# A change to a kernel

A Trainium2 kernel in raw Bass. Each change is traced through the code before it is run; then its result is given, and at the end why.

## The inputs

From the reference program:

~~~python
D_MODEL = 1024
BATCH = 1
SEQ = 512
DEPTH = 1
HEAD_DIM = 64
RWKV_WIDTH = D_MODEL // 2
RWKV_HEADS = RWKV_WIDTH // HEAD_DIM
DECAY_LORA = 64
ICLR_LORA = 64
RWKV_GN_EPS = 64e-5
NSA_WIDTH = D_MODEL // 4
NSA_HEADS = NSA_WIDTH // HEAD_DIM
N_BRANCH = 3
CMP_BLOCK = 32
CMP_STRIDE = 16
SEL_BLOCK = 64
SEL_TOPK = 16
WINDOW = 512
MEM_LEN = 256
MEM_WIDTH = D_MODEL // 4
MEM_HEADS = 4
MEM_HEAD_DIM = MEM_WIDTH // MEM_HEADS
MIX_WIDTH = RWKV_WIDTH + NSA_WIDTH + MEM_WIDTH
ROPE_THETA = 500000.0
ROPE_DIM = HEAD_DIM // 4
Q_BLOCK = 128
NORM_EPS = 1e-6
NEG_INF = -1e30
FORCE_SCORE = 1e4
RWKV_SIZES = (RWKV_WIDTH, RWKV_WIDTH, RWKV_WIDTH, RWKV_WIDTH, DECAY_LORA, ICLR_LORA)
NSA_SIZES = (NSA_WIDTH, NSA_WIDTH, NSA_HEADS * N_BRANCH) + (HEAD_DIM,) * 6
MEM_SIZES = (MEM_WIDTH, MEM_WIDTH)
RWKV_COLS = sum(RWKV_SIZES)
NSA_COLS = sum(NSA_SIZES)
MEM_COLS = sum(MEM_SIZES)
IN_COLS = RWKV_COLS + NSA_COLS + MEM_COLS
DEPTH_2 = 2
N_MIXERS = 2
N_HGRN_LAYERS = DEPTH_2 // 2
def setup_inputs(seed=0):
    out = dict(first_inputs(seed))
    for name, value in second_inputs(seed + 1).items():
        if name != "x":
            out[name + "_2"] = value
    return out
def setup_inputs(seed=0):
    import zlib
    import numpy as np
    out = dict(_drawn_inputs(seed))
    spreads = {}
    factors = {'rwkv_w_up': 8.0,
     'rwkv_k_k': 4.885,
     'rwkv_k_a': 3.099,
     'rwkv_ln_w': 4.143,
     'rwkv_ln_b': 8.0,
     'nsa_gate_b': 6.118,
     'nsa_out_g': 4.246,
     'mem_norm_g': 2.758,
     'mem_out_g': 4.009,
     'att_g_cq_2': 8.0,
     'att_w_iq_2': 3.383,
     'att_g_ik_2': 8.0,
     'att_b_ik_2': 8.0,
     'hgrn_lb_logits_2': 4.644,
     'hgrn_g_norm_2': 8.0}
    for name, (base, spread) in spreads.items():
        noise = np.random.default_rng([zlib.crc32(name.encode()), seed]).standard_normal(out[name].shape)
        drawn = base * np.exp(spread * noise) if base else spread * noise
        out[name] = jnp.asarray(drawn.astype(out[name].dtype))
    for name, factor in factors.items():
        out[name] = (out[name] * factor).astype(out[name].dtype)
    return out
~~~

## The kernel

This version passes the check below. Parts that the changes do not touch are left out, as marked.

~~~python
from contextlib import ExitStack
import numpy as np
import concourse.bass as bass
from concourse import mybir
F32 = mybir.dt.float32
F32R = mybir.dt.float32r
I32 = mybir.dt.int32
ALU = mybir.AluOpType
ACT = mybir.ActivationFunctionType
AX = mybir.AxisListType
P = 128
T = 512
# ... lines 13 to 38 left out
    return plan, at
PLAN, SLABS = stream_plan()
VECS = {}
NVEC = 0
for _name, _n in (("norm_in_g", 8), ("mem_norm_g", 8), ("mu", 17), ("w0", 4), ("a0", 4), ("k_k", 4), ("k_a", 4),
                  ("r_k", 4), ("ln_w", 4), ("ln_b", 4), ("nsa_g", 2), ("mem_g", 2), ("final_g", 8), ("g_cq", 2),
                  ("g_ik", 1), ("b_ik", 1), ("lb0", 8), ("lb1", 8), ("g_norm", 1), ("ln_g", 32), ("ln_b2", 32),
                  ("inv_q", 1), ("inv_i", 1)):
    VECS[_name] = NVEC
    NVEC += _n
CONSTS = ("ident", "ones", "blk", "rot_q", "rot_i", "gmask", "dmask_u", "dmask_l", "omask_u", "causal", "pairmask", "pick")
CB = {n: i for i, n in enumerate(CONSTS)}
class Ctx:
    def __init__(self, nc, ctx, aps):
        self.nc, self.ctx, self.a = nc, ctx, aps
        self.stage_sems = []
        self.bank = [ctx.enter_context(nc.psum_tensor(f"bank{i}", [P, T], F32)) for i in range(8)]
        self.ring = self.sb("ring", [P, RING, KT, P])
        self.slab_ready = [nc.alloc_semaphore(f"slab_ready{i}") for i in range(RING)]
        self.slab_cast = nc.alloc_semaphore("slab_cast")
        self.slab_split = nc.alloc_semaphore("slab_split")
        self.slab_done = nc.alloc_semaphore("slab_done")
    def sb(self, name, shape, dt=F32):
        return self.ctx.enter_context(self.nc.sbuf_tensor(name, shape, dt))
# ... lines 63 to 69 stand in the diff
    def load_slabs(self, sp, first, last):
        def load(n, i, j):
            s = n % RING
            if n >= RING:
                sp.wait_ge(self.slab_split, i * RING + (n - RING + 1))
            sp.dma_start(self.ring[:, s, :, :].rearrange("p k c -> p (k c)"), self.a["wstream"][j, :, :])\
              .then_inc(self.slab_ready[s], 16)
        n = first
        while n < min(last, RING):
            load(n, 0, n)
            n += 1
        turns = (last - n) // RING
        if turns >= 2:
            with sp.Fori(0, turns) as i:
                for u in range(RING):
                    load(n + u, i, i * RING + (n + u))
            n += turns * RING
        for m in range(n, last):
            load(m, 0, m)
    def place_parts(self, tile, place=None, held=PARTS):
        flat = self.workr if place is None else place.rearrange("p a b -> p (a b)")
        self.parts = flat[:, tile * T:(tile + 4 * held) * T].rearrange("p (s a k c) -> p s a k c", s=held, a=2, k=KT)
        self.first, self.held = 0, held
        self.third = {}
# ... lines 94 to 185 left out
        c.h, c.y, c.big, c.work = (plain.enter_context(c.nc.sbuf_tensor(n, s, F32)) for n, s in shapes.items())
# ... lines 187 to 216 left out
def stage_in(c):
# ... lines 218 to 222 left out
    squares_m = wk(c, 7 * T, KT, M)
    mem = TileParts(c, "in_mem", memt, wkr(c, 7 * T, KT, M), wkr(c, 11 * T, KT, M))
    hp = TileParts(c, "in_h", c.x, c.hr, c.yr)
    c.place_parts(23)
    loaded, mem_loaded, consts, reset_in = c.sem("in_loaded"), c.sem("in_mem_loaded"), c.sem("in_consts"), c.sem("in_reset")
    squares, stats, roots, inverses = (c.sem(f"in_{n}") for n in ("squares", "stats", "roots", "inverses"))
    memh_ready, h_ready, mem_done, mem_out = (c.sem(f"in_{n}") for n in ("memh_ready", "h_ready", "mem_done", "mem_out"))
    gl_done, gl_out, scaled, omu_ready = (c.sem(f"in_{n}") for n in ("gl_done", "gl_out", "scaled", "omu_ready"))
    free = [c.sem(f"in_free{i}") for i in range(RING)]
    n_mem = PLAN["mem"]
    tables = 5
    ar, bk = rwkv_views(c)
    rkv = iclr = rwkv_rkv(c)
    n, excl, cum = (c.big[:, t:t + 4, :] for t in (17, 21, 25))
    tmp, inv = c.big[:, 29, :], c.big[:, 31, :]
    sig = [wk(c, (20 + m) * T, T) for m in range(3)] + [c.big[:, 30, :]]
    r, k, vv, wa = (c.big[:, t:t + 4, :] for t in (PR_R, PR_K, PR_V, PR_WA))
    sq_out, sums_made, root_out, inv_out, spread, n_out = (c.sem(f"rp_{x}") for x in
        ("sq_out", "sums_made", "root_out", "inv_out", "spread", "n_out"))
    tanh, up_made, up_out, summed, excl_out, exp_out, chain_s = (c.sem(f"rp_{x}") for x in
        ("tanh", "up_made", "up_out", "summed", "excl_out", "exp_out", "chain"))
    rk_out, rk_made, y_out = (c.sem(f"rp_{x}") for x in ("rk_out", "rk_made", "y_out"))
    sums_bank, up_banks, spread_banks, rk_banks = c.bank[7], c.bank[5:7], (c.bank[4], c.bank[7]), c.bank[5:7]
    chunks = lambda x: x.rearrange("p (c s) -> p c s", s=CH)
    def slab(i):
        return i if i < RW_HEAD else i + 4
    with nc.Block(no_gpsimd_drain=True) as block:
        @block.sync
        def _(sp):
            for i in range(KT // 2):
                sp.dma_start(c.x[:, 2 * i:2 * i + 2, :], a["xt"][:, 2 * i:2 * i + 2, :]).then_inc(x_loaded[i], 16)
            sp.dma_start(c.reset[:, :], a["reset"]).then_inc(reset_in, 16)
            c.load_slabs(sp, 0, PLAN["ns"] + RING)
        @block.scalar
        def _(act):
            for dst, src in ((c.vecs[:, :], a["vecs"]), (c.cst[:, :, :], a["cst"]), (c.wgl[:, :, :], a["wgl"]), (c.wup[:, :], a["wup"]),
                             (c.gateb[:, :], a["gateb"].to_broadcast([P, 12]))):
                act.dma_start(dst, src).then_inc(loaded, 16)
            act.dma_start(memt, a["memt"]).then_inc(mem_loaded, 16)
            for m in range(KT):
                norm.scalar_square(act, x_loaded, m)
            act.wait_ge(consts, 1)
            norm.scalar(act)
            for t in range(PARTS):
                c.cast_slab(act, t)
            for t in range(KT):
                act.wait_ge(h_ready, t + 1)
                hp.scalar(act, t)
            act.wait_ge(mem_loaded, 16)
            for t in range(KT):
                act.activation(squares_m[:, t, :], memt[:, t, :], ACT.Square).then_inc(squares, 1)
            act.wait_ge(omu_ready, 1)
            def tile_out(i):
# ... lines 276 to 328 left out
        def _(pool):
            for j, v in enumerate((EPS, 1e-5, 64e-5, float(np.pi / 2))):
# ... lines 331 to 548 left out
def stage_rwkv_chunks(c):
# ... lines 550 to 567 left out
    made_at = {key: i + 1 for i, key in enumerate(steps)}
    out_at, turn, before, held = {}, {}, {}, {}
# ... lines 570 to 584 left out
                                               ("products_made", "vector_out", "scalar_out", "pool_split", "pool_decay"))
    tables, half = c.sem("rc_tables"), c.sem("rc_state_half")
    gn_sq, gn_var, gn_root, gn_inv, gn_scaled, shifted = (c.sem(f"rc_gn_{n}") for n in
                                                          ("squares", "variance", "root", "inverse", "scaled", "bonus_shifted"))
    rkv = rwkv_rkv(c)
    squares, var, root, inv = wk(c, 13312, T), wk(c, 13824, 8), wk(c, 13832, 8), wk(c, 13840, 8)
    centre, centre_in = wk(c, 13952, P), c.sem("rc_centre")
    by_head = lambda x: x.rearrange("p (h d) -> p h d", d=HD)
    def bank(key):
        return c.bank[turn[key]]
    def need(eng, *key):
        e, n = out_at[key]
        eng.wait_ge(dve_out if e == "dve" else act_out, n)
    def need_made(eng, key):
        eng.wait_ge(made, made_at[key])
    def rows(ch):
        return HALVES[ch % 2]
    def heads(x, ch, h):
        return x[rows(ch), h * HD:(h + 1) * HD]
    def h8(x, ch):
        return x[rows(ch), :].rearrange("p (h t) -> p h t", h=8)
    def halves(key):
        return [bank(key)[HD * i:HD * i + HD, 0:4 * HD].rearrange("p (h t) -> p h t", h=4) for i in range(2)]
    def by_parity(x, at):
        v = x[at, :].rearrange("p (h t) -> p h t", h=8)
        return v[:, 0:8:2, :], v[:, 1:8:2, :]
    with nc.Block(no_gpsimd_drain=True) as block:
        @block.sync
        def _(sp):
            sp.dma_start(centre, c.a["centre"]).then_inc(centre_in, 16)
            for name, dst in nsa_tables(c).items():
                sp.dma_start(dst, c.a[name]).then_inc(tables, 16)
            c.load_slabs(sp, n_ns + RING, PLAN["out"] + RING)
            sp.wait_ge(tables, 16 * len(nsa_tables(c)))
        @block.tensor
        def _(pe):
            def room(*keys):
                for key in keys:
                    if before.get(key):
                        need(pe, *before[key])
            def each(*products):
                for h in range(8):
                    for (name, ch), lhs, rhs in products:
                        mm = pe.matmul(halves((name, ch))[h % 2][:, h // 2, :], heads(lhs, ch, h), heads(rhs, ch, h),
                                       start=True, stop=True)
                        if h == 7:
                            mm.then_inc(made, 1)
            def dense(j, p):
                n = n_ns + j
                if p == 0:
                    c.raw_wait(pe, n)
                    if j:
                        c.slab_done_wait(pe, n - 1)
                for k in (2 * p, 2 * p + 1):
# ... lines 639 to 789 left out
        def _(act):
# ... lines 791 to 814 left out
            for lv, level in enumerate(levels):
# ... lines 816 to 852 left out
        def _(dve):
# ... lines 854 to 917 left out
            for lv, level in enumerate(levels):
# ... lines 919 to 928 left out
class Attend:
# ... lines 930 to 952 left out
    def tensor_turn(self, pe, n):
# ... lines 954 to 972 left out
        if 0 <= n - self.SUM < len(units):
# ... lines 974 to 979 left out
            for x, (j, w) in enumerate(u.parts):
# ... lines 981 to 1019 left out
            den, inv = (x[:, i + 1 - self.group:i + 1] for x in (self.den, self.inv))
            if units[i].keep is not None:
                ch.link(dve.tensor_scalar(den, den, 1e-30, None, ALU.max))
            ch.link(dve.reciprocal(inv, den))
            dve.wait_ge(self.summed, i + 1)
            pv = self.c.bank[self.OUT[g % 2]][:, 0:self.group * HD].rearrange("p (h d) -> p h d", d=HD)
            self.finishes[g](dve, ch, pv, inv).then_inc(self.finished, 1)
    def turns(self):
        return range(len(self.units) + self.SUM)
NC = (T - 32) // 16 + 1
def nsa_padded(c):
    return wk(c, 14592, 2, 2, M), wk(c, 13568, 2, T)
def stage_middle(c):
    nc, a = c.nc, c.a
    tab = nsa_tables(c)
    cos, sin, pos, w1, w2k, w2v = (tab[n] for n in ("cosn", "sinn", "cpos", "cw1", "cw2k", "cw2v"))
    qr, ks, kw = wk(c, 0, 2, T), wk(c, 1024, T), wk(c, 1536, T)
    vs, vw = wk(c, 2048, QT, HD), wk(c, 2304, QT, HD)
    ub, hc = wk(c, 4608, 32, NC), wk(c, 12000, 2, NC)
    kc, vc = wk(c, 5856, 2, NC), wk(c, 5952, HD)
    km, odd = nsa_padded(c)
    padded, x_loaded, gated = c.sem("np_padded"), c.sem("np_x_loaded"), c.sem("np_gated")
    rot, cosd, sind, roped, dup, vt_made, vt_out = (c.sem(f"np_{n}") for n in
        ("rot", "cosd", "sind", "roped", "dup", "vt_made", "vt_out"))
    ub_out, h_made, h_out, kv_made = (c.sem(f"np_{n}") for n in ("ub_out", "h_made", "h_out", "kv_made"))
    pairs = [(c.big[0:HD, PN_S, :], ks[0:HD, :], HD), (c.big[0:HD, PN_W, :], kw[0:HD, :], HD),
             (c.big[:, PN_Q, :], qr[:, 0, :], P), (c.big[:, PN_Q + 1, :], qr[:, 1, :], P)]
    with nc.Block(no_gpsimd_drain=True) as block:
        @block.sync
        def _(sp):
            for i in range(KT // 2):
                sp.dma_start(c.x[:, 2 * i:2 * i + 2, :], a["xt"][:, 2 * i:2 * i + 2, :]).then_inc(x_loaded, 16)
            for i, x in enumerate((ks, kw)):
                sp.wait_ge(roped, 1 + i)
                sp.dma_start(odd[HD:P, i, :], x[0:HD, :]).then_inc(dup, 16)
            sp.wait_ge(dup, 32)
            sp.wait_ge(x_loaded, 16 * (KT // 2))
        @block.tensor
        def _(pe):
            for i, (src, _, n) in enumerate(pairs):
                pe.matmul(c.bank[4 + i][0:n, :], con(c, "rot_q")[0:n, 0:n], src, start=True, stop=True).then_inc(rot, 1)
            for i, t in enumerate((PN_S, PN_W)):
                for q in range(QT):
                    mm = pe.transpose(c.bank[2 + i][:, q * P:(q + 1) * P], c.big[:, t, q * P:(q + 1) * P], con(c, "ident"))
                mm.then_inc(vt_made, 1)
            pe.wait_ge(ub_out, 1)
            for l in range(32):
                for i, rows in enumerate(HALVES):
                    mm = pe.matmul(c.bank[i][0:HD, 0:NC], w1[rows, l, :], ub[rows, l, :], start=l == 0, stop=l == 31)
                    if l == 31:
                        mm.then_inc(h_made, 1)
            pe.wait_ge(h_out, 2)
            pe.matmul(c.bank[0][:, 64:64 + NC], w2k, hc[0:HD, 0, :], start=True, stop=True).then_inc(kv_made, 1)
            pe.matmul(c.bank[1][0:NC, 64:128], hc[0:HD, 1, :], w2v, start=True, stop=True).then_inc(kv_made, 1)
        @block.scalar
        def _(act):
            for g in range(4):
                act.activation(c.big[:, PR_G + g, :], c.big[:, PR_G + g, :], ACT.Silu).then_inc(gated, 1)
            for i, v in enumerate((vs, vw)):
# ... lines 1079 to 1087 left out
            for i, half in enumerate(HALVES):
# ... lines 1089 to 1092 left out
        def _(pool):
# ... lines 1094 to 1098 left out
            for i, half in enumerate(HALVES):
# ... lines 1100 to 1107 left out
        def _(dve):
# ... lines 1109 to 1113 left out
            for i, (src, dst, n) in enumerate(pairs):
# ... lines 1115 to 1123 left out
def stage_nsa(c):
# ... lines 1125 to 1139 left out
            ch.link(dve.tensor_tensor(g, inv, c.gate[:, q, :].rearrange("p (h b) -> p h b", b=3)[:, :, b], ALU.mult))
            if b == 0:
                return dve.tensor_tensor(dst, pv, spread(g), ALU.mult)
            ch.link(dve.tensor_tensor(tmp, pv, spread(g), ALU.mult))
            return dve.tensor_tensor(dst, dst, tmp, ALU.add)
        return finish
    def plain(q):
        def finish(dve, ch, pv, inv):
            return dve.tensor_tensor(out[:, q, 4:8, :], pv, spread(inv), ALU.mult)
        return finish
    for q in range(QT):
        cols, keys = slice(q * P, (q + 1) * P), (q + 1) * P
        causal = c.maskf[:, (QT - 1 - q) * P:T]
        sel, win = ((x[:, 0:keys], odd[:, i, 0:keys]) for i, x in enumerate((ks, kw)))
        units += [Unit(c.big[:, PN_Q + h // 2, cols], kc[:, h % 2, :], NC, cmask[:, 0, q, :], [vc[0:NC, :]], keep=cmask[:, 1, q, :])
                  for h in range(4)]
        units += [Unit(qr[:, h // 2, cols], sel[h % 2], keys, causal, [vs[:, j, :] for j in range(q + 1)]) for h in range(4)]
        units += [Unit(c.big[:, PM_Q + h // 2, cols], km[:, h % 2, h // 2, :], M, c.maskf[:, 0:M],
                       [c.vm[:, j, h * HD:(h + 1) * HD] for j in range(2)]) for h in range(4)]
        units += [Unit(qr[:, h // 2, cols], win[h % 2], keys, causal, [vw[:, j, :] for j in range(q + 1)]) for h in range(4)]
        finishes += [gated(q, 0), gated(q, 1), plain(q), gated(q, 2)]
    head, tail = OutHead(c), OutTail(c, out)
    def aside(pe, n):
        head.tensor(pe, n)
        tail.tensor(pe, at, n)
    fill = {n: 12 if n == 0 else 1 for n in range(len(units)) if n == 0 or head.turn_of(n + Attend.TURN) is None}
    at = Attend(c, "na", units, 8576, 4, finishes, fill, (3, 4), aside)
    with nc.Block(no_gpsimd_drain=True) as block:
        @block.sync
        def _(sp):
            c.load_slabs(sp, PLAN["out"] + RING, PLAN["out"] + MIX_TILES)
        @block.tensor
        def _(pe):
            for n in at.turns():
                at.tensor_turn(pe, n)
            tail.dense(pe, at, 0)
            tail.turn_last(pe, at)
            tail.dense(pe, at, 1)
        @block.scalar
        def _(act):
            head.scalar(act, None)
            for n in at.turns():
                at.scalar_turn(act, n)
                head.scalar(act, n)
                tail.scalar(act, n)
            tail.scalar_last(act)
        @block.vector
        def _(dve):
            head.vector(dve, None)
            for n in at.turns():
                at.vector_turn(dve, n)
                head.vector(dve, n)
                tail.vector(dve, at, n)
            tail.vector_last(dve, at)
class OutTail:
# ... lines 1195 to 1421 left out
class Norm:
# ... lines 1423 to 1471 left out
    def tensor(self, pe, added):
# ... lines 1473 to 1489 left out
        for j, row in enumerate((4, 5)[:2 if self.kind == "ln" else 1]):
# ... lines 1491 to 1605 left out
        return self.c.hr[:, k, :], self.c.yr[:, k, :]
    def wait_banks(self, pe):
        pe.wait_ge(self.normed, KT)
def dsa_parts(c):
    return 22, None
DSA_THIRD = 24
def ffn_apart(gu):
    return {gu: 8, gu + 1: 12, gu + 4: 8, gu + 5: 12}
def hgrn_apart(n0):
    return {n0: 0, n0 + 1: 4, n0 + 2: 16 + 4 * ((n0 + 3) % HG_HELD), n0 + 3: 16 + 4 * ((n0 + 4) % HG_HELD), n0 + 4: 12}
def ffn_parts(c):
    return 24, c.bigr[:, :, :]
def stage_project(c, tag, slab, alpha, norm, next_parts, src=None, begun=0, parts=(1,)):
    nc = c.nc
    added = c.sem(f"{tag}_added")
    ahead = slab + KT
    raw = Raw(c, tag, ahead, *norm[1:], wkr(c, T, KT, T), wkr(c, 12 * T, KT, T))
    norm = Norm(c, tag, c.big, 10, *norm, raw=raw)
    c.norm = norm
    def here():
        c.place_parts(*parts)
        c.place_apart(ffn_apart(ahead))
    here()
    yp = parts_of(c, f"{tag}_y", c.y if src is None else src)
    def after():
        c.place_parts(*next_parts(c))
        return ahead
    with nc.Block(no_gpsimd_drain=True) as block:
        @block.sync
        def _(sp):
            c.load_slabs(sp, slab + RING, slab + KT + RING)
        @block.tensor
        def _(pe):
            for m in range(2 if begun == KT else 0, KT):
                c.slab_wait(pe, slab + m)
                for k in range(begun if m < 2 else 0, KT):
                    if m == 0 and not begun:
                        yp.wait(pe, k)
                    if m == KT - 1:
                        if k == KT - 2:
                            norm.early_values(pe, added)
                        elif k == KT - 1:
                            norm.early_squares(pe)
                    mm = product(pe, c.bank[m][:, :], c.slab_parts(slab + m, k), yp.tile(k), k == 0, k == KT - 1)
                    if m == KT - 2:
                        if k == 0:
                            pe.wait_ge(added, 3)
                        raw.columns(pe, k)
                mm.then_inc(c.slab_done, 1)
            norm.tensor(pe, added)
        @block.scalar
        def _(act):
            act.preload_act_table(ACT.Sqrt)
            if not begun:
                open_dense(c, yp, slab, act=act)
# ... lines 1661 to 1665 left out
        @block.gpsimd
        def _(pool):
            norm.pool(pool)
        @block.vector
        def _(dve):
            if not begun:
                open_dense(c, yp, slab, dve=dve)
            for m in range(KT):
                c.split_slab(dve, slab + m + PARTS)
                if m:
                    raw.vector(dve, m - 1)
                c.slab_done_wait(dve, slab + m)
                dve.scalar_tensor_tensor(c.x[:, m, :], c.x[:, m, :], alpha, c.bank[m][:, :], ALU.mult, ALU.add).then_inc(added, 1)
                norm.vector_add(dve, added, m)
            norm.vector(dve, after())
def stage_out(c):
    tag, half = "out", KT // 2
    slab, slabs = PLAN["out"] + half, MIX_TILES // 2
    added, made = c.sem("out_added"), c.sem("out_made")
    norm = Norm(c, tag, c.big[:, 8:16, :], 10, "rms", ("final_g", 0), None, 0)
    c.place_parts(0, c.bigr)
    here = c.parts
    c.norm = norm
    def next_stage():
        c.place_parts(*dsa_parts(c))
        c.place_apart({slab + slabs + 2: DSA_THIRD})
        return slab + slabs
    with c.nc.Block(no_gpsimd_drain=True) as block:
        @block.sync
        def _(sp):
            c.load_slabs(sp, slab + slabs, slab + slabs + RING)
        @block.tensor
        def _(pe):
            for m in range(KT):
                n = slab + m // 2
                c.slab_wait(pe, n)
                cols = slice(OutTail.DONE if m < 2 else 0, T)
                for k in range(half):
                    mm = product(pe, c.bank[m][:, cols], c.slab_parts(n, m % 2 * half + k),
                                 (c.hr[:, half + k, cols], c.yr[:, half + k, cols]), k == 0, k == half - 1)
                mm.then_inc(c.slab_done if m % 2 else made, 1)
            norm.tensor(pe, added)
        @block.scalar
        def _(act):
            act.preload_act_table(ACT.Sqrt)
            for m in range(KT):
                if m % 2 == 0 and m // 2 + PARTS < slabs:
                    c.cast_slab(act, slab + m // 2 + PARTS)
                norm.scalar_square(act, added, m)
            norm.scalar(act, next_stage())
            c.parts = here
        @block.gpsimd
        def _(pool):
            norm.pool(pool)
        @block.vector
# ... lines 1721 to 1757 left out
def stage_ffn(c, layer):
# ... lines 1759 to 1761 left out
    added, silu_out, prod_out, cast_out, hidden_out = (c.sem(f"{tag}_{n}") for n in
        ("added", "silu_out", "prod_out", "hidden_cast", "hidden_out"))
    xp = Apply(c, f"{tag}x", opened=[wk(c, (29 + u) * T, T) for u in range(2)])
    g, b = ("ln_g", (2 * layer + 1) * KT), ("ln_b2", (2 * layer + 1) * KT)
    raw = None if layer else Raw(c, tag, dn + FT, g, b, c.yr, c.hr)
    norm = Norm(c, tag, c.h if layer else c.big[:, 22:24, :], 27, "ln", g, b, raw=raw)
    silu, prod = wk(c, T, 2, T), wk(c, 3 * T, 2, T)
    hid, hid_lo = c.bigr, wkr(c, 5 * T, FT, T)
    c.norm = norm
    def here():
        c.place_parts(*ffn_parts(c))
        c.place_apart(ffn_apart(gu))
    def onward():
        c.place_apart({} if layer else hgrn_apart(dn + FT))
    here()
    down_made = c.sem(f"{tag}_down_made")
    gates = None if layer else ForgetGates(c)
    down_end = [((m + 1) * FT - 1) // KT for m in range(KT)]
    down_bank = lambda m: c.bank[(m + 4) % 8][:, :]
    last = SLABS if layer else dn + FT + RING
    def after():
        if layer:
            return None
        c.place_parts(*hgrn_parts(c))
        c.place_apart(hgrn_apart(dn + FT))
        return dn + FT
    with nc.Block(no_gpsimd_drain=True) as block:
        @block.sync
        def _(sp):
            c.load_slabs(sp, gu + RING, last)
        @block.tensor
        def _(pe):
            def gate_up(u, i):
                c.slab_wait(pe, gu + u, i)
                for k in range(KT):
                    mm = product(pe, c.bank[u % 4][:, :], c.slab_parts(gu + u, k), xp.tile(k), k == 0, k == KT - 1)
                mm.then_inc(c.slab_done, 1)
            xp.raw_products(pe)
            stream_pair(c, pe, gu + 2, xp, c.bank[2:4])
            for u in range(4, 8):
                if u < 6:
                    xp.opened_copied_wait(pe, u - 4)
                else:
                    pe.wait_ge(prod_out, 2)
                gate_up(u, 0)
            onward()
            with pe.Fori(2, FT // 2) as i:
                for u in range(4):
                    pe.wait_ge(prod_out, i * 2 - 1 if u < 2 else i * 2)
                    gate_up(u, i)
            for n in range(KT * FT):
                m, j = n // FT, n % FT
                if n % KT == 0:
# ... lines 1815 to 1901 left out
            low(0, 0)
            multiplied(0, 1)
            low(0, 1)
            onward()
            with dve.Fori(1, FT // 2) as i:
                turn(i)
            if gates:
                gates.vector(dve)
            made = 0
            for s in range(FT):
                if s + PARTS < FT or raw:
                    c.split_slab(dve, dn + s + PARTS)
                if s in down_end:
                    m = down_end.index(s)
                    if raw and m:
                        raw.vector(dve, m - 1)
                    if (m + 1) * FT % KT == 0:
                        c.slab_done_wait(dve, dn + s)
                    else:
                        made += 1
                        dve.wait_ge(down_made, made)
                    dve.scalar_tensor_tensor(c.x[:, m, :], c.x[:, m, :], ALPHA, down_bank(m), ALU.mult, ALU.add).then_inc(added, 1)
                    norm.vector_add(dve, added, m)
            norm.vector(dve, after())
def stage_store(c, out):
    stored = c.sem("stored")
    x = Apply(c, "st", parts=False)
    with c.nc.Block(no_gpsimd_drain=True) as block:
        @block.sync
        def _(sp):
            for k in range(KT):
                sp.wait_ge(x.final, k + 1)
                sp.dma_start(out[:, k, :], c.x[:, k, :]).then_inc(stored, 16)
            sp.wait_ge(stored, KT * 16)
        @block.scalar
        def _(act):
            x.scalar(act)
        @block.vector
        def _(dve):
            x.vector(dve)
IH = 8
TOPK = T // 4
CODY = (6.28125, float(2 * np.pi - 6.28125))
UQ_BANK = (2, 3, 0, 1)
ROUND = 12582912.0
def dsa_views(c):
    v = {}
    v["q"], v["qi"] = c.big[:, 0:8, :], c.big[:, 8:16, :]
    v["kv"] = (c.big[:, 16:18, :], c.big[:, 19:21, :])
    v["ki"], v["cq"], v["k"], v["v"] = c.big[:, 18, :], c.big[:, 19:21, :], c.big[:, 21, :], c.big[:, 22, :]
    v["vt"] = c.big[:, 23, :].rearrange("p (q d) -> p q d", q=QT)
    v["mask"] = c.big[:, 24:28, :]
    v["wi"] = wk(c, 15800, QT, IH)
    return v
def stage_dsa_in(c):
# ... lines 1957 to 1959 left out
    sem = lambda n: c.sem(f"di_{n}")
    loaded, tab, sins, free, chain, chain_a = sem("loaded"), sem("tab"), sem("sins"), sem("free"), sem("chain"), sem("chain_a")
    raw_out, sq_made, sq_out, root_out, normed, kin = (sem(n) for n in ("raw_out", "sq_made", "sq_out", "root_out", "normed", "kin"))
    q_made, q_out, rot_made, cosd, roped, dup, misc, wi_made = (sem(n) for n in
        ("q_made", "q_out", "rot_made", "cosd", "roped", "dup", "misc", "wi_made"))
    zeroed = sem("zeroed")
    kroped, misc2, kin_c, kin_s = sem("kroped"), sem("misc2"), sem("kin_centred"), sem("kin_scaled")
    k_rot, v_turned, cq_sums, cq_spread, ki_mean, ki_sums, ki_spread, ki_rot = (sem(n) for n in
        ("k_rot", "v_turned", "cq_sums", "cq_spread", "ki_mean", "ki_sums", "ki_spread", "ki_rot"))
    cq_inv, ki_inv = sem("cq_inv"), sem("ki_inv")
    cosi, sini = wk(c, 0, T), wk(c, T, T)
    ang, posi = wk(c, 2 * T, 2, T), c.work[:, 4 * T:5 * T].bitcast(I32)
    tmp = wk(c, 5 * T, 4, T)
    raw = wk(c, 9 * T, 4, T)
    sinq = wk(c, 13 * T, 3, T)
    sq = wk(c, 16 * T, 3, T)
    wwi = wk(c, 19 * T, KT, IH)
    tables = ((c.cos[:, :], c.sin[:, :], "inv_q"), (cosi, sini, "inv_i"))
    kdst = wk(c, 20 * T, T)
    cq_st, ki_st = (tmp[:, 0, 8 * i:8 * i + 8].rearrange("p (a q) -> p a q", a=2) for i in range(2))
    KI_COS = 6
    def cos_of(n):
        return n + 2 if n < KI_COS else n + 3
    c.place_parts(*dsa_parts(c))
    c.place_apart({n0 + 2: DSA_THIRD})
    xp = Apply(c, "dx")
    cqp = TileParts(c, "di_cq", v["cq"], c.bigr[:, 28:30, :], c.bigr[:, 30:32, :])
    with nc.Block(no_gpsimd_drain=True) as block:
        @block.sync
        def _(sp):
            sp.dma_start(posi, a["pos"].to_broadcast([P, T])).then_inc(loaded, 16)
            sp.dma_start(wwi, a["wwi"]).then_inc(loaded, 16)
            c.load_slabs(sp, n0 + RING, nu + 4 + RING)
            sp.wait_ge(kroped, 1)
            sp.wait_ge(zeroed, 2)
            for j in range(2):
                for i, half in enumerate(HALVES):
                    sp.dma_start(v["kv"][i][half, j, :], kdst[HALVES[j], :]).then_inc(dup, 16)
            sp.wait_ge(dup, 64)
        @block.tensor
        def _(pe):
            one = con(c, "ones")[:, 0:1]
            def column_sums(bank, x, first, last):
                for q in range(QT):
                    for half in HALVES:
                        mm = pe.matmul(bank[half, q:q + 1], x[:, q * P:(q + 1) * P][:, half], one, start=first and q == 0,
                                       stop=last, skip_group_check=True)
                return mm
            def spread_rows(bank, row):
                for q in range(QT):
                    mm = pe.matmul(bank[:, q * P:(q + 1) * P], row[:, q:q + 1].to_broadcast([P, P]), con(c, "ident"),
                                   start=True, stop=True)
                return mm
            def gate_weights(k):
                for q in range(QT):
# ... lines 2015 to 2095 left out
        def _(act):
# ... lines 2097 to 2104 left out
            for i, (co, si, _) in enumerate(tables):
# ... lines 2106 to 2162 left out
        def _(dve):
# ... lines 2164 to 2166 left out
            for i, (co, si, inv) in enumerate(tables):
# ... lines 2168 to 2281 left out
def stage_dsa(c):
    nc = c.nc
    v = dsa_views(c)
    sem = lambda n: c.sem(f"ix_{n}")
    made, relu_out, taken, chain = sem("made"), sem("relu_out"), sem("taken"), sem("chain")
    relu = wk(c, 0, 3, T)
    score = wk(c, 3 * T, 3, T)
    best = wk(c, 6 * T, 8)
    late = (1, 2, 3)
    items = [(q, h) for q in late for h in range(IH)]
    twice, beside_end = 4, 12
    beside = lambda n: range(IH + 2 * n, IH + 2 * n + 2) if n < twice else range(IH + twice + n, IH + twice + n + 1) if n < beside_end else ()
    item_bank = lambda n: c.bank[n % 4] if n < IH else c.bank[5 if n % 2 else 7]
    early, late_out = c.big[:, 28:32, :].rearrange("p a b -> p (a b)"), wk(c, 18 * T, 4 * T)
    out = [x.rearrange("p (q h d) -> p q h d", q=2, d=HD)[:, q, :, :] for x in (early, late_out) for q in range(2)]
    begin = Begin(c, out)
    units, finishes = [], []
    def plain(q, kvh):
        def finish(dve, ch, pv, inv):
            return dve.tensor_tensor(out[q][:, 8 * kvh:8 * kvh + 8, :], pv, inv.unsqueeze(2).to_broadcast([P, 8, HD]), ALU.mult)
        return finish
    for q in (0, *late):
        keys = (q + 1) * P
        for h in range(16):
            kvh = h // 8
            units.append(Unit(v["q"][:, h // 2, q * P:keys], v["kv"][h % 2][:, kvh, 0:keys], keys, v["mask"][:, q, 0:keys],
                              [v["vt"][:, j, kvh * HD:(kvh + 1) * HD] for j in range(q + 1)]))
        finishes += [plain(q, 0), plain(q, 1)]
    fill = {n: 1 if n > 16 else 2 for n in range(4, len(units)) if begin.group_of(n + Attend.TURN, 0) is None}
    at = Attend(c, "da", units, 8 * T, 8, finishes, fill, (3, 4), lambda pe, n: begin.tensor(pe, at, n))
    with nc.Block(no_gpsimd_drain=True) as block:
        @block.tensor
        def _(pe):
            def item(n, free):
                q, h = items[n]
                if free > 0:
                    pe.wait_ge(relu_out, free)
                pe.matmul(item_bank(n)[:, 0:(q + 1) * P], v["qi"][:, h, q * P:(q + 1) * P], v["ki"][:, 0:(q + 1) * P],
                          start=True, stop=True).then_inc(made, 1)
            for n in range(IH):
                item(n, n - 3)
                warm(c, pe, c.bank[4], 1)
            pe.wait_ge(relu_out, IH)
            for n in at.turns():
                for x in beside(n):
                    item(x, x - 1 if x >= IH + 2 else 0)
                if n == beside_end:
                    pe.wait_ge(relu_out, len(items))
                at.tensor_turn(pe, n)
            begin.dense(pe, at, 0)
            begin.turn(pe, at, len(finishes) - 1)
            begin.dense(pe, at, 1)
        @block.scalar
        def _(act):
            def item(n):
                q, _ = items[n]
                act.wait_ge(made, n + 1)
                if n >= 3:
# ... lines 2340 to 2401 left out
def stage_hgrn(c):
# ... lines 2403 to 2407 left out
    qe_out, qc_out, ke_out, ki_out, at_out, state_out, y_out, sq_out = (sem(n) for n in
        ("qe_out", "qc_out", "ke_out", "ki_out", "at_out", "state_out", "y_out", "sq_out"))
    vt_made, kt_made, a_made, u_made, o_made, sum_made, spread, v_out, kt_out, root, small, tile_out = (sem(n) for n in
        ("vt_made", "kt_made", "a_made", "u_made", "o_made", "sum_made", "spread", "v_out", "kt_out", "root", "small", "tile_out"))
    scaled, high_out, low_out = sem("scaled"), sem("high_out"), sem("low_out")
    spread_banks = c.bank[2:5]
    early, late = slice(0, QT * (HG - 1)), slice(QT * (HG - 1), QT * HG)
    ahead = HG_TILES + 2
    two = lambda at: [wk(c, at + T * i, T) for i in range(2)]
    b, eb, qe, ke, qc, vt, kt, at, sq = (two(2 * T * i) for i in range(9))
    sb = [wk(c, 18 * T + i * 2 * T, NCH, P) for i in range(2)]
    floor, gain = forget_rows(c)
    st = wk(c, 22 * T + 128, 4, 4 * HG)
    ki = [wk(c, (23 + 4 * i) * T, 4, NSUB, P) for i in range(2)]
    q, fg, vv, sg = ([c.big[:, 2 * i + j, :] for j in range(2)] for i in range(4))
    y = c.big[:, 8:16, :]
    diff = c.big[:, 28:32, :].rearrange("p a b -> p (a b)").rearrange("p (x y z) -> p x y z", x=4, y=NSUB)
    vt_bank, kt_bank, a_bank, u_banks, o_bank = c.bank[2], c.bank[3], c.bank[4], c.bank[5:7], c.bank[7]
    sums = c.bank[6][:, 3 * P:3 * P + 4 * HG]
    chunks = lambda x: x.rearrange("p (c s) -> p c s", s=CH)
    subs = lambda x: x.rearrange("p (c s) -> p c s", s=SUB)
    c.place_parts(*hgrn_parts(c))
    c.place_apart(hgrn_apart(n0))
    xp = Apply(c, "hx", opened=[fg[0], vv[0]], shared=True)
    made = lambda u: c.bank[u + 3 if u in (2, 3) else u % 2]
    def by_sub(x, i):
        return x[:, :, i, :].rearrange("p a (e s) -> p a e s", e=2)[:, :, :, 0:SUB * (i + 1)]
    with nc.Block(no_gpsimd_drain=True) as block:
        @block.sync
        def _(sp):
            sp.dma_start(c.cos[:, :], c.a["reset"]).then_inc(c.reset_in, 16)
            c.load_slabs(sp, n0 + RING, n0 + HG_TILES + RING)
            sp.wait_ge(c.reset_in, 16)
        @block.tensor
        def _(pe):
            def dense(u, ks=range(KT)):
                if ks[0] == 0:
                    c.slab_wait(pe, n0 + u)
                    if u < 6:
                        xp.opened_copied_wait(pe, u - 4)
                    else:
                        pe.wait_ge(tile_out, u - 1)
                for k in ks:
                    mm = product(pe, made(u)[:, :], c.slab_parts(n0 + u, k), xp.tile(k), k == 0, k == KT - 1)
                if k == KT - 1:
                    mm.then_inc(c.slab_done, 1)
            def spread_head(h):
                pe.wait_ge(small, 1 if h < HG - 1 else 2)
                if h >= 3:
                    pe.wait_ge(scaled, h - 2)
                else:
                    pe.wait_ge((v_out, kt_out, at_out)[h], HG)
                for t in range(QT):
                    mm = pe.matmul(spread_banks[h % 3][:, t * P:(t + 1) * P], st[:, 2, QT * h + t:QT * h + t + 1].to_broadcast([P, P]),
# ... lines 2462 to 2755 left out
            means(late, HG)
            scale(3)
            low(2)
            inverse(late, 4)
            for h in range(4, HG):
                scale(h)
                low(h - 1)
            low(HG - 1)
def program(nc, aps, out):
    with ExitStack() as ctx:
        c = Ctx(nc, ctx, aps)
        alloc(c)
        stages = (
            lambda: stage_in(c),
            lambda: stage_rwkv_chunks(c),
            lambda: stage_middle(c),
            lambda: stage_nsa(c),
            lambda: stage_out(c),
            lambda: stage_dsa_in(c),
            lambda: stage_dsa(c),
            lambda: stage_project(c, "wo", PLAN["wo"], ALPHA, ("ln", ("ln_g", 0), ("ln_b2", 0)), ffn_parts, begun=KT // 2, parts=dsa_parts(c)),
            lambda: stage_ffn(c, 0),
            lambda: stage_hgrn(c),
            lambda: stage_project(c, "ho", PLAN["ho"], ALPHA, ("ln", ("ln_g", 2 * KT), ("ln_b2", 2 * KT)), ffn_parts, begun=KT, parts=hgrn_parts(c)),
# ... lines 2780 to 2788 stand in the diff
def _vecs(i):
    def col(v):
        return np.asarray(v, np.float32).reshape(-1, P).T
    inv_q = np.float32(500000.0) ** (-np.arange(8, dtype=np.float32) / np.float32(8))
    inv_i = np.float32(500000.0) ** (-np.arange(0, 32, 2, dtype=np.float32) / np.float32(32))
    vq = np.zeros((P, 1), np.float32)
    vi = np.zeros((P, 1), np.float32)
    for h in (0, 64):
        vq[h:h + 8, 0] = vq[h + 8:h + 16, 0] = inv_q
    vi[0:16, 0] = vi[16:32, 0] = inv_i
    parts = [("norm_in_g", i["norm_in_g"]), ("mem_norm_g", i["mem_norm_g"]), ("mu", i["rwkv_mu"]), ("w0", i["rwkv_w0"]),
             ("a0", i["rwkv_a0"]), ("k_k", i["rwkv_k_k"]), ("k_a", i["rwkv_k_a"]), ("r_k", i["rwkv_r_k"]),
             ("ln_w", i["rwkv_ln_w"]), ("ln_b", i["rwkv_ln_b"]), ("nsa_g", i["nsa_out_g"]), ("mem_g", i["mem_out_g"]),
             ("final_g", i["norm_final_g"]), ("g_cq", i["att_g_cq_2"]), ("g_ik", i["att_g_ik_2"]),
             ("b_ik", i["att_b_ik_2"]), ("lb0", i["hgrn_lb_logits_2"][0]), ("lb1", i["hgrn_lb_logits_2"][1]),
             ("g_norm", i["hgrn_g_norm_2"]), ("ln_g", i["ln_g_2"]), ("ln_b2", i["ln_b_2"])]
    return np.concatenate([col(v) for _, v in parts] + [vq, vi], axis=1)
def _consts():
    z = {n: np.zeros((P, P), np.float32) for n in CONSTS}
    r = np.arange(P)
    z["ident"][r, r] = 1
    z["ones"][:] = 1
    z["blk"][:] = (r[:, None] // HD == r[None, :] // HD)
    for h in (0, 64):
# ... lines 2813 to 2908 left out
~~~

## The check

Each version is built for the chip and then run in the instruction-level simulator with its race detector on. The run must end, and the outputs must be finite and agree with the reference within bounds. A version can fail by a data race, a semaphore race, a deadlock, NaN or inf, wrong values, a read of memory that it has not written, or a refusal by the build. The simulator fills memory that was never written with NaN and refuses most reads of bytes that still belong to an earlier tile.

## Change 1, to the kernel above

~~~diff
--- before.py
+++ after.py
@@ -63,7 +63,7 @@
     def sem(self, name):
         self.stage_sems.append(self.nc.alloc_semaphore(name))
         return self.stage_sems[-1]
-    def end_stage(self):
+    def clear_semaphores(self):
         self.nc.clear_and_free_semaphores(self.stage_sems)
         self.nc.all_engine_barrier()
         self.stage_sems = []
@@ -2780,9 +2780,11 @@
             lambda: stage_ffn(c, 1),
             lambda: stage_store(c, out),
         )
-        for stage in stages:
+        clear_behind = (3, 7, 10, len(stages) - 1)
+        for n, stage in enumerate(stages):
             stage()
-            c.end_stage()
+            if n in clear_behind:
+                c.clear_semaphores()
 def _tiles(w, kt=KT):
     n = w.shape[1] // P
     return w.reshape(kt, P, n, P).transpose(2, 1, 0, 3)
~~~

### Trace

1. The diff, in order.
   - Hunk 1 renames `end_stage` to `clear_semaphores`. The body is unchanged: `clear_and_free_semaphores(self.stage_sems)`, `all_engine_barrier()`, `self.stage_sems = []`.
   - Hunk 2 adds `clear_behind = (3, 7, 10, len(stages) - 1)` and an enumerated loop that clears only behind those indices. It touches every semaphore made by `c.sem`, and one barrier per skipped boundary. No tile, bank or shape changes.

2. Which stages form a group? The tuple counts: 0 in, 1 rwkv_chunks, 2 middle, 3 nsa, 4 out, 5 dsa_in, 6 dsa, 7 `wo`, 8 ffn 0, 9 hgrn, 10 `ho`, 11 ffn 1, 12 store. `len(stages) - 1` is 12. The groups are {0..3}, {4..7}, {8..10}, {11, 12}. Nine of the thirteen boundaries lose the clear and its barrier, and the last group is still cleared.

3. Does any later stage count on a zero that is no longer made? `c.sem` calls `alloc_semaphore` each time and appends the result. A semaphore not freed is still held, so the next stage receives a different one. Stage 4 has `added = c.sem("out_added")` and stage 7 has `c.sem(f"{tag}_added")` with tag `wo`, so `dve... .then_inc(added, 1)` in stage 4 leaves its count on another semaphore. In stage 7, `pe.wait_ge(added, 3)` starts from a fresh one. Recycled indices come only from groups that were cleared. Stage-local counts still begin at zero.

4. What of counters that live through stages? `slab_ready`, `slab_cast`, `slab_split` and `slab_done` come from `nc.alloc_semaphore` in `Ctx.__init__` and never enter `stage_sems`. Waits such as `sp.wait_ge(self.slab_split, i * RING + (n - RING + 1))` already use global slab numbers. Neither version clears them between stages.

5. Does the missing `all_engine_barrier()` leave memory of two stages unordered? An example is stage 1, where DVE and ACT write the `c.big` tiles, and stage 2, where `pe.matmul(c.bank[4 + i]..., src)` reads `c.big[:, PN_Q, :]` with no semaphore in front of it.
   - If the removed barrier were the only order, this would race on SBUF and on the banks.
   - In the old body, the clear stands before that barrier. A clear issued while another engine could still sit at `wait_ge(added, 3)` would itself be a semaphore race, so order must come before the clear.
   - Each stage body is one `with nc.Block(no_gpsimd_drain=True)`, whose exit joins the engines; the keyword names only the GpSimd drain as left out. The second barrier kept the next stage from using a semaphore before its clear had finished. With no clear, that need is gone.

6. Are DMAs in flight at a boundary covered? Stage 2 ends with `sp.wait_ge(dup, 32)` and `sp.wait_ge(x_loaded, 16 * (KT // 2))`; stage 1 ends with `sp.wait_ge(tables, ...)`; stage 5 with `sp.wait_ge(dup, 64)`; stage 9 with `sp.wait_ge(c.reset_in, 16)`. Slab loads that run on use `slab_ready`, which consumers wait for. The removed barrier waited for no DMA semaphore, so nothing is lost here.

7. Does the count fit? The Trainium skill gives 256 hardware semaphores per NeuronCore, of which some are reserved. Printed names in stage 0: 4 + 4 + 4 + 4, then `free` with RING entries, 6 + 7 + 3 of `rp_`, and the `x_loaded` set. Stage 1 prints about 15 and stage 2 prints 14. Group 2's stage 5 prints 6 + 6 + 8 + 1 + 4 + 8 + 2 = 35, stage 6 has 4, and stages 4 and 7 have 3 direct ones. Stage 9 prints 8 + 12 + 3. The helper classes `Norm`, `Raw`, `Apply`, `Attend`, `OutHead`, `OutTail` and `Begin` add further ones in left-out lines. With around ten each, the largest group lands near 130 to 160. An exact total cannot be formed, but the printed part leaves room.

8. Could two semaphores now bear one name? Printed prefixes inside a group differ: `in_`, `rp_`, `rc_`, `np_`, `na`; then `out`, `di_`, `dx`, `ix_`, `da`, `wo`; then the ffn tag, `hx`, `ho`. The prefixes of `Begin` and `ForgetGates` stand in lines left out, so no clash is shown.

9. Weighing. The riskiest point is stage 2's unguarded read of `c.big` after stage 1. It is closed by the Block exit, which already had to order the engines ahead of the old clear. Semaphore exhaustion is the remaining possibility, and the printed counts speak against it. The forecast is that the version runs to the end with the same values.

Verdict before the run: it passes the check (chance of passing: 84 in 100).

### Result

The version failed with a data race.

~~~text
RaceCondition: Single-core race (core 0)
READ(work) without proper synchronization with prior op WRITE(work) which is Pool instruction #28, but this READ is only synchronized with Pool instructions through #27.
Prior Instruction I-382 :  PL TensorTensor wait:S[rp_exp_out]>=3 out=[dt.float32@work_set+64:[[15872, 128], [128, 8], [1, 64]]] in=[dt.float32@big_set:[[16384, 128], [1, 512]], dt.float32@work_set+10240:[[15872, 128], [1, 512]]] op=AluOpType.mult 
Current Instruction I-1415 :  PE Matmult out=[dt.float32@bank0_set:[[512, 64], [1, 128]]] in=[dt.float32@work_set:[[15872, 64], [1, 128]], dt.float32@work_set+4096:[[15872, 64], [1, 64]]] start_tensor_calc=True stop_tensor_calc=True tile_size=(64, 64) tile_position=(0, 0) 
~~~

## Trying a fix

The earlier access is a Pool TensorTensor, instruction #28, which waits on `rp_exp_out` (stage 0) and writes `work` from offset 64: eight runs of 64, 128 apart. The PE Matmult, likely of stage 1, reads columns 0 to 127 of `work`, so 64 to 127 overlap; it is ordered only behind Pool #27. Step 5 named `no_gpsimd_drain=True` yet took the Block exit to join Pool: Pool can pass that exit with #28 unfinished. The loop of change 1 dropped `end_stage`'s `all_engine_barrier()` at this boundary together with the clear. A repair must make every engine wait for Pool's completed work at each boundary without a clear. The loop covers all nine alike, whichever stages use Pool, and leaves the four grouped clears alone.

~~~diff
--- before.py
+++ after.py
@@ -2786,4 +2786,6 @@
             if n in clear_behind:
                 c.clear_semaphores()
+            else:
+                c.nc.all_engine_barrier()
 def _tiles(w, kt=KT):
     n = w.shape[1] // P
~~~

The barrier returns to the nine boundaries that lost it, so Pool #28 should finish before stage 1 reads `work`; clears still stand only behind the four groups. Stage semaphores are no more than in the failing version, which reached the simulator, so their count fits. The remaining risk is that the removed clear, rather than the barrier, ordered Pool, or that a later race was hidden. The old sequence passed, which makes success likely. Chance of passing: 86 in 100.

The patched version passed the check.

The run confirms that a barrier at the boundaries without a clear closes the race, with the four grouped clears kept; the patched version was not run on a chip. It cures the fault but orders more than the message asks for: the message needs the PE to wait for one Pool write at one boundary, so the try's "must make every engine wait" is too strong. All nine boundaries join every engine again, and none was tested alone. The patch takes back the part of the change that dropped those nine barriers. The body of `all_engine_barrier()` is not printed; that it waits for Pool's completed work rests on the passing run. That the reader belongs to stage 1 remains a guess at left-out lines, marked "likely".

## Why change 1 failed

The deciding rule comes from the message together with the keyword in the code: a Block end without the Pool drain does not order Pool's last work. Before the change, `end_stage` gave that order; the patched run shows that a barrier without the clear gives it too.

A chip could be harmed too. The GPSIMD page lets completion hold back only what waits on the instruction's semaphore, so the PE could read stale `work`. Whether the timing ever loses there is not run.

The trace in hindsight. Step 5 asked the right question, but counted Pool's unfinished work as covered by the Block ("whose exit joins the engines") and assumed that the removed barrier served only the clear: "With no clear, that need is gone". Its argument that "order must come before the clear" speaks at most for waits on semaphores: a Pool instruction that is past its wait can still be writing. Step 9 rested its forecast on the same exit. For the DVE and ACT writes of its example the message does not refute "It is closed by the Block exit"; the error is that Pool's writes were not weighed apart.

The printed code argued against both. `no_gpsimd_drain=True` exempts exactly one engine, and `end_stage` ran `all_engine_barrier()` behind every stage. Pool computes inside the stages (`def _(pool):`), so a last write that no other wait covered needed the order that `end_stage` gave. The PSUM page also separates dispatch from completion. The patched version, which passed, puts the barrier back without the clear, so the need for order did not go away with the clear.

Step 5 tried the boundary from stage 1 to stage 2, and step 9 named that one as riskiest; the message's write belongs to stage 0, the first boundary to lose its barrier. The counts of stages and boundaries in step 2 and the printed semaphore counts in step 7 hold on recount (stage 1 prints 14 for its "about 15"); the 130 to 160 is an estimate that the left-out lines decide.

To carry over. When a change drops a barrier between stages, check for each engine what the remaining stage end waits for. Behind a Block that leaves out the Pool drain, a Pool access and a later stage's access to the same bytes need some other order between them, if either of the two writes.
